# A change to a kernel

A Trainium2 kernel in raw Bass. Each change is traced through the code before it is run; then its result is given, and at the end why.

## The inputs

From the reference program:

~~~python
D_MODEL = 1024
BATCH = 1
SEQ = 2048
DEPTH = 1
DEC_BATCH = 8
DEC_SEQ = 1
PAST_LEN = 8192
PAGE_SIZE = 128
MIX_WIDTH = D_MODEL
ATT_WIDTH = MIX_WIDTH // 2
SSM_WIDTH = MIX_WIDTH - ATT_WIDTH
HEAD_DIM = 64
N_ATT_HEADS = ATT_WIDTH // HEAD_DIM
SSM_GROUP_CH = 16
N_SSM_GROUPS = SSM_WIDTH // SSM_GROUP_CH
SSM_STATE = 64
IN_WIDTH = 3 * ATT_WIDTH + SSM_WIDTH
D_FF = 2816
CONV_W = 3
Q_BLOCK = 128
RMS_EPS = 1e-6
DT_MIN = 1e-3
DT_MAX = 1e-1
SB_BIAS_INIT = -6.0
kernel_name = "hymba_stickbreak_s5_convffn_step"
~~~

The reference program's inputs, by name, type and shape:

~~~text
x_prompt: float32 [1, 2048, 1024]
x_sample: float32 [8, 1, 1024]
cache_k: float32 [1, 640, 128, 8, 64]
cache_v: float32 [1, 640, 128, 8, 64]
state_ssm_re: float32 [1, 8, 32, 64]
state_ssm_im: float32 [1, 8, 32, 64]
state_ffn_conv: float32 [1, 8, 2, 2816]
page_table: int32 [8, 64]
g_pre_mix: float32 [1, 1024]
w_in: float32 [1, 1024, 2048]
sb_bias: float32 [1, 8]
g_att_out: float32 [1, 512]
lam_re: float32 [1, 32, 64]
lam_im: float32 [1, 32, 64]
log_dt: float32 [1, 32]
b_re: float32 [1, 32, 64, 16]
b_im: float32 [1, 32, 64, 16]
c_re: float32 [1, 32, 16, 64]
c_im: float32 [1, 32, 16, 64]
d_skip: float32 [1, 32, 16]
w_glu: float32 [1, 512, 512]
g_ssm_out: float32 [1, 512]
w_out: float32 [1, 1024, 1024]
g_post_mix: float32 [1, 1024]
g_pre_ffn: float32 [1, 1024]
w_gate: float32 [1, 1024, 2816]
w_up: float32 [1, 1024, 2816]
conv_w: float32 [1, 3, 2816]
conv_b: float32 [1, 2816]
w_down: float32 [1, 2816, 1024]
g_post_ffn: float32 [1, 1024]
~~~

## The kernel

This version passes the check below. Parts that the changes do not touch are left out, as marked.

~~~python
import math
from contextlib import ExitStack
import concourse.bass as bass
from concourse import mybir
F32 = mybir.dt.float32
F32R = mybir.dt.float32r
I32 = mybir.dt.int32
ALU = mybir.AluOpType
ACT = mybir.ActivationFunctionType
AX = mybir.AxisListType
P = 128
D = 1024
KD = D // P
T = 2048
NS = 8
NT = T + NS
H, HD = 8, 64
AW = H * HD
QT = AW // P
G, GC, NP = 32, 16, 64
PAIRS = G // 2
L = 8
NC = T // L
FF = 2816
FT = FF // P
# ... lines 26 to 31 stand in the diff
GELU_SET = 11
class Stage:
# ... lines 34 to 40 left out
    def sb(self, name, shape, dt=F32):
        return self.ctx.enter_context(self.nc.sbuf_tensor(f"{self.name}_{name}", shape, dt))
# ... lines 43 to 46 left out
    def sem(self, name):
        self.signals.append(self.nc.alloc_semaphore(name=f"{self.name}_{name}"))
        return self.signals[-1]
    def sems(self, name, n):
        return [self.sem(f"{name}{i}") for i in range(n)]
# ... lines 52 to 63 left out
def project_qku(nc, A, keep, xh, xl):
    with ExitStack() as ctx:
# ... lines 66 to 69 left out
        ktok, kstok = work[:, 0:T].rearrange("p (n c) -> p n c", c=P), work[0:NS, T:T + P]
        k_sb = m.sb("k_sb", [P, NT])
        junk = k_sb[:, 2 * CH:2 * CH + D]
# ... lines 73 to 75 left out
        xg = m.sb("xg", [P, 2, KD, P])
        w = {x: m.sb(f"w{x}", [P, KD, P]) for x in "qku"}
# ... lines 78 to 84 stand in the diff
        normed, turned, gained, x_hi, x_lo = (m.sem(n) for n in ("normed", "turned", "gained", "x_hi", "x_lo"))
        w_hi, w_lo = ({x: m.sem(f"w{x}_{part}") for x in "qku"} for part in ("hi", "lo"))
        w_loaded = {x: m.sem(f"w{x}_loaded") for x in "qku"}
        w_used = m.sem("w_used")
# ... lines 89 to 101 stand in the diff
        def first_evac(x, r):
# ... lines 103 to 108 stand in the diff
                def load_x(t):
                    s, n, _ = place(t)
                    if t >= XS:
                        sp.wait_ge(turned, t - XS + 1)
                    src = x_p[t] if t < LASTX else A["x_sample"].rearrange("b o d -> (b o) d")
# ... lines 114 to 126 left out
                def store_k(i):
                    sp.wait_ge(k_copied, (i + 1) * 5)
                    sp.dma_start(A["k_prompt"][0, 0].rearrange("(n p) h d -> p n (h d)", p=P)[:, :, bass.ds(i * P, P)],
                                 ktok).then_inc(ktok_stored, 16)
                    sp.dma_start(A["k_sample"][0, :, 0].rearrange("b h d -> b (h d)")[:, bass.ds(i * P, P)],
                                 kstok).then_inc(ktok_stored, 16)
# ... lines 133 to 138 stand in the diff
                sp.wait_ge(ktok_stored, 32 * QT)
                for done in (q_stored, k_stored, u_stored):
                    sp.wait_ge(done, 16 * QT)
            @block.gpsimd
            def _(pool):
                pool.memset(ident[:], 0.0).then_inc(consts, 1)
                pool.memset(mhalf[:], -0.5).then_inc(consts, 1)
                pool.memset(eps[:], EPS).then_inc(consts, 1)
                pool.wait_ge(consts, 3)
                pool.affine_select(out=ident[:], in_=ident[:], compare_op=ALU.not_equal, fill=1.0, base=0,
                                   pattern=[[-1, P]], channel_multiplier=1).then_inc(consts, 1)
                for t in range(LASTX + 1):
                    s, n, _ = place(t)
# ... lines 152 to 157 stand in the diff
                    s, n, _ = place(t)
                    act.wait_ge(x_loaded[s], 16 * (t // XS + 1))
                    act.wait_ge(squared, t)
                    act.activation(junk[0:n, :], xt[0:n, s, :], ACT.Square, scale=D ** -0.5,
                                   accum_out=ss[0:n, s, :]).then_inc(squared, 1)
                def high(t):
                    _, n, cols = place(t)
                    act.wait_ge(gained, t + 1)
                    act.activation(xh[:, :, cols], xg[:, t % 2, :, 0:n], ACT.Copy).then_inc(x_hi, 1)
                def split(x, i):
                    act.wait_ge(w_loaded[x], i * 16 + 16)
                    act.activation(wh[x][:], w[x][:], ACT.Copy).then_inc(w_hi[x], 1)
                def first_copy(x, r):
                    o, n = chunk(r)
                    first = r % 2 if r < NCH else T_BANK
                    act.wait_ge(chunk_ready, first_evac(x, r))
                    if x == "q":
                        act.activation(qu_sb[:, o:o + n], bank[:, first, 0:n], ACT.Copy, scale=HD ** -0.5).then_inc(qk_evac, 1)
                    else:
                        if r == 2:
# ... lines 178 to 183 stand in the diff
                for t in range(LASTX + 1):
                    if t + 3 <= LASTX:
# ... lines 186 to 192 left out
                    if s == 1 and r >= 2:
                        first_copy("k", r - 2)
# ... lines 195 to 203 stand in the diff
                        act.wait_ge(chunk_ready, i * 15 + first + tc + 1)
                        act.activation(sb[:, o:o + n], bank[:, tc, 0:n], ACT.Copy, scale=scale).then_inc(qk_evac, 1)
                    act.wait_ge(qk_evac, i * 10 + first + PER)
# ... lines 207 to 209 left out
                def column_tile(i, last, copied):
                    act.wait_ge(u_stored, i * 16)
                    if copied:
                        act.wait_ge(qk_evac, 2 * PER)
# ... lines 214 to 219 left out
                    act.wait_ge(k_turned, i * 5)
                    if copied:
                        store(k_sb, i, k_stored, A["kT"])
                    else:
                        out_copy("k", k_sb, i, PER, k_stored, A["kT"], 1.0)
# ... lines 225 to 230 stand in the diff
                        act.wait_ge(w_used, i * 3 + 3)
                        split("u", i + 1)
                column_tile(0, False, True)
                with act.Fori(1, QT - 1) as i:
                    column_tile(i, False, False)
                column_tile(QT - 1, True, False)
            @block.vector
            def _(dve):
# ... lines 239 to 242 left out
                def gain(t):
                    _, n, _ = place(t)
                    dve.wait_ge(turned, t + 1)
                    if t >= 2:
                        dve.wait_ge(x_lo, t - 1)
# ... lines 248 to 251 left out
                def low(t):
                    _, n, cols = place(t)
                    dve.wait_ge(x_hi, t + 1)
                    dve.tensor_tensor(xl[:, :, cols], xg[:, t % 2, :, 0:n], xh[:, :, cols].bitcast(F32), ALU.subtract
                                      ).then_inc(x_lo, 1)
                def split(x, i):
                    dve.wait_ge(w_hi[x], i + 1)
# ... lines 259 to 264 stand in the diff
                        norm(t + 2)
# ... lines 266 to 270 left out
                low(LASTX)
                u3 = qu_sb[:, 0:T].rearrange("p (t k) -> p t k", t=L)
                def column_tile(i, last):
# ... lines 274 to 277 left out
                    for tc in range(PER):
                        o, n = chunk(tc)
                        dve.wait_ge(chunk_ready, i * 15 + 2 * PER + tc + 1)
                        if tc < NCH:
                            dve.tensor_copy(u3[:, :, tc * (CH // L):(tc + 1) * (CH // L)],
# ... lines 283 to 295 stand in the diff
                with dve.Fori(1, QT - 1) as i:
                    column_tile(i, False)
                column_tile(QT - 1, True)
            @block.tensor
            def _(pe):
                pe.wait_ge(consts, 4)
# ... lines 302 to 311 left out
                def part(x, tc, out, ks):
                    o, n = chunk(tc)
                    for k in ks:
                        for z, (a, t) in enumerate(((wh, xh), (wh, xl), (wl, xh))):
                            last = pe.matmul(out[:, 0:n], a[x][:, k, :], t[:, k, o:o + n],
                                             start=(k == 0 and z == 0), stop=(k == KD - 1 and z == 2))
# ... lines 318 to 331 stand in the diff
                    for s in range(XS):
                        t = XS * (r + 1) + s
                        if t <= LASTX:
                            turn(t)
                        x = "qk"[s // 2]
                        first = r % 2 + (K_BANK if x == "k" else 0)
                        if s % 2 == 0:
                            pe.wait_ge(x_lo, XS * (r + 1))
                            pe.wait_ge(w_lo[x], 1)
                            if r >= 2:
                                pe.wait_ge(qk_evac, first_evac(x, r - 2))
                            part(x, r, bank[:, first, :], range(HALF))
# ... lines 344 to 373 stand in the diff
    b_raw = m.far("b_raw", [P, 2, PAIRS, GC])
# ... lines 375 to 391 left out
    return dict(m=m, raw=raw, c_raw=c_raw, ldt=ldt, b_raw=b_raw, cT=cT, dT=dT, lam=lam, sm=sm, e_base=e_base, ang=ang, cnt=cnt, sc=sc, rho8=rho8, pw=pw, pwd=pwd, bb=bb, CL=CL, tmp=tmp, turn_by=turn_by)
def project_v(nc, A, keep, xh, xl, pre):
    with ExitStack() as ctx:
# ... lines 395 to 398 left out
        v_bank = m.ps("bank", [P, 4, AW])
        bank = m.ps("bank_pre", [P, 3, CH])
        ident = keep["ident"]
# ... lines 402 to 603 left out
        ident = keep["ident"]
# ... lines 605 to 625 left out
        bank = m.ps("bank2", [P, 8, CH])
# ... lines 627 to 905 left out
PP = 2
# ... lines 907 to 913 left out
def stage_attention(nc, A, keep):
# ... lines 915 to 925 left out
    with ExitStack() as ctx:
        m = Stage(nc, ctx, "att")
        ident = keep["ident"]
        NX, NW, NZ = 4, 4, 5
# ... lines 930 to 934 left out
        X = m.sb("X", [P, NX, CH])
        Wt = m.sb("Wt", [P, NW, CH])
        S = m.sb("S", [P, 2, CH])
# ... lines 938 to 944 left out
        one = m.sb("one", [P, 1])
# ... lines 946 to 954 left out
        R = m.sb("R", [P, H, NPG + 1])
# ... lines 956 to 958 left out
        bank = m.ps("bank3", [P, 8, CH])
        O_B, S_B = NZ, 7
        row_loaded, waited = m.sem("row_loaded"), m.sem("waited")
        table_loaded, table_ready = m.sem("table_loaded"), m.sem("table_ready")
        loaded, consts, wide_set = m.sem("loaded3"), m.sem("consts3"), m.sem("wide_set")
# ... lines 964 to 984 left out
        VG = 2 * PP
        QUAD = P // VG
# ... lines 987 to 1014 left out
        with nc.Block() as block:
# ... lines 1016 to 1327 left out
            def _(pe):
# ... lines 1329 to 1360 left out
                def round_(b, steps, first, last_head, rest):
                    for s in steps:
                        if not rest:
# ... lines 1364 to 1372 left out
                            for q, (key, part) in enumerate(((khl, qhh), (kh1, qlb))):
                                mm = pe.matmul(bank[:, s % NZ, o:], key[:, j * P:(j + 1) * P], part[:, c * CH + o:(c + 1) * CH],
                                               start=(q == 0), stop=(q == 1))
                                if q == 0 and diag(s):
                                    pe.matmul(bank[:, s % NZ, o:o + P], ident[:], fillm[:], start=False, stop=False,
                                              skip_group_check=True)
                            mm.then_inc(z_ready, 1)
                        r, u = behind(b, s, LAG, first, rest)
                        if u is not None:
# ... lines 1382 to 1384 left out
                            last = pe.matmul(bank[:, u % NZ, o:], negtri[:], X[:, u % NX, o:], start=False, stop=True,
                                             skip_group_check=True)
                            o2 = o + P if diag(u) else o
                            if o2 < CH:
                                pe.wait_ge(s_part, r * SUMS[-1] + SUMS[u - 1])
                                last = pe.matmul(bank[:, u % NZ, o2:], negones[:], S[:, (u - 1) % 2, o2:], start=False, stop=True,
                                                 skip_group_check=True)
# ... lines 1392 to 1426 left out
def stage_mix(nc, A, keep):
    with ExitStack() as outer:
        mo = Stage(nc, outer, "mix")
        ident, mhalf, eps = keep["ident"], keep["mhalf"], keep["eps"]
        bank = mo.ps("bank", [P, 8, CH])
        woh, wol = mo.sb("woh", [P, KD, D], F32R), mo.sb("wol", [P, KD, D], F32R)
        gm = mo.sb("gm", [P, KD])
        with ExitStack() as ctx:
            m = Stage(nc, ctx, "glu")
            ssT = m.sb("ssT", [P, QT, NT])
            zT = m.sb("zT", [P, QT, NT])
            zh, zl = (m.sb(n, [P, 2, QT, CH], F32R) for n in ("zh", "zl"))
# ... lines 1439 to 1445 stand in the diff
            glu_ready, gate_ready, ss_ready = (m.sem(n) for n in ("glu_ready", "gate_ready", "ss_ready"))
            def chunk(tc):
                return (tc * CH, CH) if tc < NCH else (T, NS)
# ... lines 1449 to 1456 stand in the diff
                    with nc.allow_non_contiguous_dma(reason="gains per partition"):
                        for j, x in enumerate(("g_att_out", "g_ssm_out")):
                            sp.dma_start(gm[:, j * QT:(j + 1) * QT], A[x].rearrange("o (k p) -> p (o k)", p=P)).then_inc(gm_loaded, 16)
                    for k in range(KD):
# ... lines 1461 to 1476 stand in the diff
                            for k in range(QT):
                                for q, (w, z) in enumerate(((wgh, zh), (wgh, zl), (wgl, zh))):
                                    last = pe.matmul(bank[:, i % 4, 0:n], w[:, k, co * P:(co + 1) * P], z[:, tc % 2, k, 0:n],
                                                     start=(k == 0 and q == 0), stop=(k == QT - 1 and q == 2))
                            last.then_inc(glu_ready, 1)
                            i += 1
                @block.scalar
                def _(act):
                    def z_high(tc):
                        o, n = chunk(tc)
                        act.wait_ge(z_loaded[tc], 16)
# ... lines 1488 to 1496 stand in the diff
                        if tc < NCH:
                            z_high(tc + 1)
                        for co in range(QT):
                            act.wait_ge(glu_ready, i + 1)
                            if i >= 2:
                                act.wait_ge(ss_ready, i - 1)
                            act.activation(half[:, i % 2, 0:n], bank[:, i % 4, 0:n], ACT.Sigmoid).then_inc(gate_ready, 1)
                            if tc < NCH and co % 2 == 1:
                                k = i // 2
                                act.wait_ge(wo_scaled, k + 1)
                                act.activation(woh[:, k, :], wo[:, k % 2, :], ACT.Copy).then_inc(wo_hi, 1)
                            i += 1
                @block.vector
# ... lines 1510 to 1521 stand in the diff
                        if tc < NCH:
                            z_low(tc + 1)
                        for co in range(QT):
                            if tc < NCH and co % 2 == 0:
                                k = i // 2
                                dve.wait_ge(gm_loaded, 32)
                                dve.wait_ge(wo_loaded[k % 2], 16 * (k // 2 + 1))
# ... lines 1529 to 1543 left out
        with ExitStack() as ctx:
# ... lines 1545 to 1549 left out
            sq = m.sb("sq", [P, KD, P])
# ... lines 1551 to 1553 left out
            xt = m.sb("xt", [P, 2, KD, P])
            one = m.sb("one", [P, 1])
# ... lines 1556 to 1561 stand in the diff
            y_ready, y_squared, y_scaled = m.sem("y_ready"), m.sem("y_squared"), m.sem("y_scaled")
            x1_ready, x1_squared, xn_ready, turned = m.sem("x1_ready"), m.sem("x1_squared"), m.sem("xn_ready"), m.sem("turned")
            xt_ready = m.sem("xt_ready")
            waited = m.sem("waited")
            x1_stored, xt_stored, one_set = m.sems("x1_stored", 2), m.sems("xt_stored", 2), m.sem("one_set")
            def rows(t):
                return NS if isinstance(t, int) and t == NTL - 1 else P
# ... lines 1569 to 1578 left out
            def before(t, n):
                return not isinstance(t, int) or t < n
            with nc.Block() as block:
# ... lines 1582 to 1621 left out
                def _(pool):
                    pool.memset(one[:], 1.0).then_inc(one_set, 1)
                    def norm(t, s, ready, summed, out, mean, width, done):
                        n = rows(t)
                        v = st[0:n, s]
                        pool.wait_ge(ready, t + 1)
                        pool.tensor_tensor(v[:, out:out + width], v[:, mean:mean + width],
                                           eps[0:n, :].to_broadcast([n, width]), ALU.add).then_inc(summed, 1)
# ... lines 1630 to 1638 stand in the diff
                    tiles(pool, tile)
                @block.scalar
                def _(act):
                    def prepare(t, s):
                        n = rows(t)
# ... lines 1644 to 1646 left out
                        act.activation(sq[:, :, 0:n], mix[:, s, :, 0:n], ACT.Square, scale=AW ** -0.5).then_inc(squared, 1)
# ... lines 1648 to 1719 left out
                    gain(NTL - 1, 0)
                @block.tensor
# ... lines 1722 to 1733 stand in the diff
                        pe.wait_ge(xn_ready, t + 1)
                        if at_least(t, 1):
                            pe.wait_ge(xt_ready, t)
                        for j in range(KD):
                            last = pe.transpose(bank[:, 4 + j // 4, (j % 4) * P:(j % 4) * P + n], xn[0:n, j * P:(j + 1) * P],
# ... lines 1739 to 1745 stand in the diff
                        for j in range(2):
                            if at_least(t, 1):
                                pe.wait_ge(y_ready if j else half_y, t * 2)
                            for c in range(2):
                                for k in range(j * QT, (j + 1) * QT):
                                    for q, (x, w) in enumerate(((mixh, woh), (mixh, wol), (mixl, woh))):
# ... lines 1752 to 1757 stand in the diff
                            turn(t - 1)
                    tiles(pe, tile)
                    turn(NTL - 1)
# ... lines 1761 to 1774 stand in the diff
        xf = stage[:, 2 * KD * P:].rearrange("p (z n) -> p z n", z=2)
        xh, xl = m.sb("xh", [P, KD, CH], F32R), m.sb("xl", [P, KD, CH], F32R)
        wh, wl = m.sb("wh", [P, 2, KD, P], F32R), m.sb("wl", [P, 2, KD, P], F32R)
        wdf = m.sb("wdf", [P, 2, D])
        wdh, wdl = m.sb("wdh", [P, 2, D], F32R), m.sb("wdl", [P, 2, D], F32R)
# ... lines 1780 to 1786 stand in the diff
        small = m.sb("small", [P, 2, NS])
        prm = m.sb("prm", [P, FT, ROWS])
        tails = m.sb("tails", [P, FT, CW - 1 + NS])
        sums = m.sb("sums", [P, 3, D])
        gpost = m.sb("gpost", [P, D])
        st = m.sb("st", [P, TB + 1, 2])
        bank = m.ps("bank", [P, 8, CH])
        G_B, U_B, SD_B, TL_B, S_B = 0, 2, 4, 5, 6
        S_G, S_U = 2 * P, 2 * P + NS
        x1 = (sums[:, 0, :], sums[:, 1, :], wdf[:, 0, :], wdf[:, 1, :])
        fy = (sums[:, 2, :], conv[:].rearrange("p c n -> p (c n)"), sums[:, 2, :], sums[:, 2, :])
        x_slot = (xf[:, 0, :], xf[:, 1, :], wdf[:, 0, 0:CH], wdf[:, 1, 0:CH])
        rows = sums[0:ROWS].rearrange("p k n -> p (k n)")[:, 0:FF]
        last_gates = sums[0:CW - 1 + NS].rearrange("p k n -> p (k n)")[:, 0:FF]
        y_s = gbuf[0:NS, :, CW - 1:]
# ... lines 1802 to 1809 stand in the diff
        wd_hi, wd_lo, wd_used = m.sem("wd_hi"), m.sem("wd_lo"), m.sem("wd_used")
# ... lines 1811 to 1813 left out
        s_made, s_copied, s_ready = m.sem("s_made"), m.sem("s_copied"), m.sem("s_ready")
        s_saved, s_tapped, s_gelu, s_h = m.sem("s_saved"), m.sem("s_tapped"), m.sem("s_gelu"), m.sem("s_h")
        sd_loaded, sd_used, sd_upper, sd_summed, sd_placed = (
            m.sems("sd_loaded", 2), m.sem("sd_used"), m.sem("sd_upper"), m.sem("sd_summed"), m.sem("sd_placed"))
        s_squared, s_mean, s_r, s_scaled, s_y, s_x1, s_stored = (
            m.sem(n) for n in ("s_squared", "s_mean", "s_r", "s_scaled", "s_y", "s_x1", "s_stored"))
        down_ready, squared, mean_ready, r_ready = (m.sem(n) for n in ("down_ready", "squared", "mean_ready", "r_ready"))
        scaled, y_ready, x1_loaded, y_stored = (m.sems(n, TB) for n in ("scaled", "y_ready", "x1_loaded", "y_stored"))
        tails_turned, tails_copied, conv_stored = m.sem("tails_turned"), m.sem("tails_copied"), m.sem("conv_stored")
        waited = m.sem("waited")
# ... lines 1824 to 1845 left out
        with nc.Block() as block:
# ... lines 1847 to 1989 left out
            def _(pe):
# ... lines 1991 to 1994 left out
                def one_block(b, last):
                    def channels(j, f):
# ... lines 1997 to 2002 left out
                        for k in range(KD):
                            if f == 0 and j == 0:
                                pe.wait_ge(x_lo, b * KD + k + 1)
                            for n, (w, x) in enumerate(((wh, xh), (wh, xl), (wl, xh))):
                                mm = pe.matmul(bank[:, first + f % 2, :], w[:, j, k, :], x[:, k, :],
                                               start=(k == 0 and n == 0), stop=(k == KD - 1 and n == 2))
                        mm.then_inc(done, 1)
                    def sample_channels(f):
# ... lines 2011 to 2014 left out
                        if f < 2:
                            pe.wait_ge(scaled[3], b)
                            pe.wait_ge(xs_loaded, 16)
                        else:
                            pe.wait_ge(s_h, f - 1)
                        for j in range(2) if f == 0 else (None,):
                            cols = slice(0, 2 * P) if j is None else slice(j * P, (j + 1) * P)
                            for k in range(KD):
                                q = k % GRP
                                mm = pe.matmul(bank[q * QUAD:(q + 1) * QUAD, S_B + f % 2, cols], xs[:, k, :],
                                               wf[:, :, k, :] if j is None else w0_s[j][:, k, :],
                                               start=(k < GRP), stop=(k >= KD - GRP), skip_group_check=True)
# ... lines 2027 to 2034 stand in the diff
                        mm.then_inc(s_ready, 1)
                    def sample_down(f):
                        if f == 0:
                            pe.wait_ge(scaled[2], b)
                            pe.wait_ge(hs_zeroed, 1)
# ... lines 2040 to 2042 left out
                        for p in range(2):
                            w = wdf[:, p, :] if f < FT - 2 else stage[:, p * D:(p + 1) * D]
                            for c in range(2):
                                q = 2 * p + c
                                mm = pe.matmul(bank[q * QUAD:(q + 1) * QUAD, SD_B, :], hs[:, f + p, :], w[:, c * CH:(c + 1) * CH],
                                               start=(f == 0), stop=(f == FT - 2), skip_group_check=True)
                        mm.then_inc(sd_used, 2)
                    def turn_tails(c):
# ... lines 2051 to 2057 left out
                        for f in range(GRP * c, end):
                            mm = pe.transpose(bank[0:CW - 1 + NS, TL_B, (f % GRP) * P:(f % GRP + 1) * P], tails[:, f, :], ident[:])
# ... lines 2060 to 2072 left out
                    for f in range(FT):
# ... lines 2074 to 2079 left out
                        for t in order:
# ... lines 2081 to 2096 left out
                            for n, (x, w) in enumerate(((hh, wdh), (hh, wdl), (hl, wdh))):
                                for c in range(2):
                                    mm = pe.matmul(bank[:, 2 * t + c, :], x[:, f, cols], w[:, sl, c * CH:(c + 1) * CH],
# ... lines 2100 to 2194 left out
            def _(dve):
                ts, tt, stt = dve.tensor_scalar, dve.tensor_tensor, dve.scalar_tensor_tensor
                def split(j, n):
                    dve.wait_ge(w_hi[j], n + 1)
                    tt(wl[:, j], wf[:, j], wh[:, j].bitcast(F32), ALU.subtract).then_inc(w_lo[j], 1)
                def split_down(b, f):
                    dve.wait_ge(wd_hi, b * FT + f + 1)
                    tt(wdl[:, f % 2, :], wdf[:, f % 2, :], wdh[:, f % 2, :].bitcast(F32), ALU.subtract).then_inc(wd_lo, 1)
                def split_x(b, k):
                    slot = k % 4 if isinstance(b, int) and b == 0 else k % 2
                    dve.wait_ge(x_hi, b * KD + k + 1)
                    tt(xl[:, k, :], x_slot[slot], xh[:, k, :].bitcast(F32), ALU.subtract).then_inc(x_lo, 1)
                split(0, 0)
# ... lines 2208 to 2214 stand in the diff
                dve.wait_ge(tails_zeroed, 1)
                dve.wait_ge(hs_zeroed, 1)
                dve.wait_ge(g_loaded, 16)
                def one_block(b, last):
                    def taps(f, s, g, end):
                        at = bass.ds(f + s, 1)
                        one = lambda x: x[:, at].rearrange("p o n -> p (o n)")
# ... lines 2222 to 2303 left out
def hybrid_layer(nc, A):
    for name, shape in (("qT", [AW, NT]), ("kT", [AW, NT]), ("uT", [AW, NT]), ("zT", [AW, NT]), ("attT", [AW, NT]),
                        ("ssT", [AW, NT]), ("x1", [NT, D]), ("xnT", [D, NT])):
# ... lines 2307 to 2313 stand in the diff
        stage_attention(nc, A, keep)
        stage_mix(nc, A, keep)
        stage_ffn(nc, A, keep)
_INS = ("x_prompt", "x_sample", "cache_k", "cache_v", "state_ssm_re", "state_ssm_im", "state_ffn_conv", "page_table",
        "g_pre_mix", "w_in", "sb_bias", "g_att_out", "lam_re", "lam_im", "log_dt", "b_re", "b_im", "c_re", "c_im", "d_skip",
        "w_glu", "g_ssm_out", "w_out", "g_post_mix", "g_pre_ffn", "w_gate", "w_up", "conv_w", "conv_b", "w_down", "g_post_ffn")
_OUTS = (("y_prompt", (1, T, D)), ("y_sample", (NS, 1, D)),
# ... lines 2321 to 2330 left out
    arrays, A = {}, {}
# ... lines 2332 to 2334 left out
        A[name] = nc.dram_tensor(f"in_{name}_dram", a.shape, mybir.dt.from_np(a.dtype), kind="ExternalInput").ap()
    for name, shape in _OUTS:
        A[name] = nc.dram_tensor(f"out_{name}_dram", shape, F32, kind="ExternalOutput").ap()
# ... lines 2338 to 2340 left out
~~~

## The check

Each version is built for the chip and then run in the instruction-level simulator with its race detector on. The run must end, and the outputs must be finite and agree with the reference within bounds. A version can fail by a data race, a semaphore race, a deadlock, NaN or inf, wrong values, a read of memory that it has not written, or a refusal by the build. The simulator fills memory that was never written with NaN and refuses most reads of bytes that still belong to an earlier tile.

## Change 1, to the kernel above

~~~diff
--- before.py
+++ after.py
@@ -26,6 +26,8 @@
 PAGE = 128
 NPG = 64
 CH = 512
+GRP = 4
+QUAD = P // GRP
 NCH = T // CH
 EPS = 1e-6
 EXP_LN_SET = 6
@@ -78,7 +80,8 @@
         wh, wl = ({x: m.sb(f"w{x}{part}", [P, KD, P], F32R) for x in "qku"} for part in ("h", "l"))
         qu_sb = m.sb("qu_sb", [P, NT])
         bank = m.ps("bank", [P, 8, CH])
-        ident, mhalf, eps = keep["ident"], keep["mhalf"], keep["eps"]
+        s_rows = m.sb("s_rows", [P, 2, P])
+        ident, mhalf, eps, sel = keep["ident"], keep["mhalf"], keep["eps"], keep["sel"]
         x_loaded = m.sems("x_loaded", XS)
         g_loaded = m.sem("g_loaded")
         squared, rms_steps, rms_ready = m.sem("squared"), m.sem("rms_steps"), m.sem("rms_ready")
@@ -89,13 +92,15 @@
         chunk_ready, qk_evac, u_evac = m.sem("chunk_ready"), m.sem("qk_evac"), m.sem("u_evac")
         q_stored, k_stored, u_stored = m.sem("q_stored"), m.sem("k_stored"), m.sem("u_stored")
         k_turned, k_copied, ktok_stored = m.sem("k_turned"), m.sem("k_copied"), m.sem("ktok_stored")
-        consts = m.sem("consts")
+        consts, waited = m.sem("consts"), m.sem("waited")
+        sel_set, s_padded, s_made, s_copied = (m.sem(n) for n in ("sel_set", "s_padded", "s_made", "s_copied"))
         w_in = A["w_in"][0].rearrange("(k p) c -> p k c", p=P)
         w_col = {"q": 0, "k": AW, "u": 3 * AW}
         x_p = A["x_prompt"][0].rearrange("(n p) d -> n p d", p=P)
         LASTX = T // P
         PER = 5
-        K_BANK, T_BANK = 2, 4
+        xs = xg[:, LASTX % 2, :, 0:QUAD]
+        K_BANK, T_BANK, S_BANK = 2, 4, 7
         HALF = KD // 2
         def place(t):
             return (t % XS, P, slice(t * P, (t + 1) * P)) if t < LASTX else (t % XS, NS, slice(T, NT))
@@ -103,6 +108,8 @@
             return (2 * r if r < NCH else 2 * NCH) + (1 if x == "q" else 2)
         def chunk(tc):
             return (tc * CH, CH) if tc < NCH else (T, NS)
+        def sample_cols(n):
+            return slice((n + 1) * P, (n + 2) * P)
         with nc.Block() as block:
             @block.sync
             def _(sp):
@@ -133,6 +140,8 @@
                 with sp.Fori(0, QT - 1) as i:
                     for n, x in enumerate("qku"):
                         sp.wait_ge(w_lo[x], i + 1)
+                        sp.nop().then_inc(waited, 1)
+                        sp.wait_ge(s_made, i * 3 + n + 1)
                         sp.dma_start(w[x][:], w_in[:, :, bass.ds((i + 1) * P + w_col[x], P)]).then_inc(w_loaded[x], 16)
                     store_k(i)
                 store_k(QT - 1)
@@ -152,6 +161,8 @@
                     pool.wait_ge(squared, t + 1)
                     rsqrt_mean(pool, rms_steps, t, rms[0:n, s, :], ss[0:n, s, :], eps[0:n, :], mhalf[0:n, :]
                                ).then_inc(rms_ready, 1)
+                pool.wait_ge(x_lo, LASTX - 1)
+                pool.memset(xg[:, LASTX % 2, :, NS:QUAD], 0.0).then_inc(s_padded, 1)
             @block.scalar
             def _(act):
                 def square(t):
@@ -178,6 +189,9 @@
                             act.wait_ge(squared, LASTX + 1)
                         second = K_BANK + first if r < NCH else T_BANK + 1
                         act.activation(k_sb[:, o:o + n], bank[:, second, 0:n], ACT.Copy).then_inc(qk_evac, 1)
+                def sample_copy(i, n, after=0):
+                    act.wait_ge(s_made, i * 3 + n + 1 + after)
+                    act.activation(s_rows[:, n % 2, :], bank[:, S_BANK, sample_cols(n)], ACT.Copy).then_inc(s_copied, 1)
                 act.wait_ge(consts, 4)
                 for t in range(3):
                     square(t)
@@ -195,9 +209,12 @@
                 first_copy("k", 2)
                 first_copy("q", 3)
                 first_copy("k", 3)
+                sample_copy(0, 0, 1)
+                sample_copy(0, 1)
                 first_copy("q", NCH)
                 first_copy("k", NCH)
                 def out_copy(x, sb, i, first, stored, dram, scale):
+                    sample_copy(i, first // PER)
                     act.wait_ge(stored, i * 16)
                     for tc in range(PER):
                         o, n = chunk(tc)
@@ -225,6 +242,7 @@
                     if not last:
                         act.wait_ge(w_used, i * 3 + 2)
                         split("k", i + 1)
+                    sample_copy(i, 2)
                     act.wait_ge(u_evac, (i + 1) * PER)
                     act.dma_start(A["uT"][bass.ds(i * P, P), :], qu_sb[:]).then_inc(u_stored, 16)
                     if not last:
@@ -259,6 +277,8 @@
                     dve.tensor_tensor(wl[x][:], w[x][:], wh[x][:].bitcast(F32), ALU.subtract).then_inc(w_lo[x], 1)
                 norm(0)
                 norm(1)
+                dve.wait_ge(consts, 4)
+                dve.tensor_reduce(sel[:], ident[:].rearrange("p (g c) -> p c g", g=GRP)[:, 0:NS, :], AX.X, ALU.add).then_inc(sel_set, 1)
                 dve.wait_ge(g_loaded, 16)
                 for t in range(LASTX + 1):
                     if t + 2 <= LASTX:
@@ -283,13 +303,15 @@
                                             bank[:, tc, :].rearrange("p (k t) -> p t k", t=L)).then_inc(u_evac, 1)
                         else:
                             dve.tensor_copy(qu_sb[:, o:o + n], bank[:, tc, 0:n]).then_inc(u_evac, 1)
-                    dve.wait_ge(ktok_stored, i * 32)
-                    for b in range(4):
-                        dve.wait_ge(k_turned, i * 5 + b + 1)
-                        dve.tensor_copy(ktok[:, 4 * b:4 * b + 4, :],
-                                        bank[:, 5 + b % 2, :].rearrange("p (n c) -> p n c", c=P)).then_inc(k_copied, 1)
-                    dve.wait_ge(k_turned, i * 5 + 5)
-                    dve.tensor_copy(kstok, bank[0:NS, 7, 0:P]).then_inc(k_copied, 1)
+                        if tc == 0:
+                            dve.wait_ge(ktok_stored, i * 32)
+                        for b in range(2 * tc, 2 * tc + 2) if tc < 2 else ():
+                            dve.wait_ge(k_turned, i * 5 + b + 1)
+                            dve.tensor_copy(ktok[:, 4 * b:4 * b + 4, :],
+                                            bank[:, 5 + b % 2, :].rearrange("p (n c) -> p n c", c=P)).then_inc(k_copied, 1)
+                        if tc == 1:
+                            dve.wait_ge(k_turned, i * 5 + 5)
+                            dve.tensor_copy(kstok, bank[0:NS, 7, 0:P]).then_inc(k_copied, 1)
                     if not last:
                         split("u", i + 1)
                 column_tile(0, False)
@@ -318,14 +340,27 @@
                     return last
                 def product(x, tc, out):
                     part(x, tc, out, range(KD)).then_inc(chunk_ready, 1)
-                def turn_keys(i):
-                    for b in range(4):
+                def sample_part(x, n):
+                    for k in range(KD):
+                        q = k % GRP
+                        mm = pe.matmul(bank[q * QUAD:(q + 1) * QUAD, S_BANK, sample_cols(n)], xs[:, k, :], w[x][:, k, :],
+                                       start=(k < GRP), stop=(k >= KD - GRP), skip_group_check=True)
+                    mm.then_inc(s_made, 1)
+                def sample_sum(i, n, out):
+                    pe.wait_ge(s_copied, i * 3 + n + 1)
+                    pe.matmul(out[:, 0:NS], s_rows[:, n % 2, :], sel[:], start=True, stop=True).then_inc(chunk_ready, 1)
+                def turn_keys(i, part):
+                    if part == 0:
+                        pe.wait_ge(qk_evac, i * 10 + 2 * PER)
+                    for b in range(2 * part, 2 * part + 2):
                         pe.wait_ge(k_copied, i * 5 if b < 2 else i * 5 + b - 1)
                         for j in range(4):
                             last = pe.transpose(bank[:, 5 + b % 2, j * P:(j + 1) * P],
                                                 k_sb[:, (4 * b + j) * P:(4 * b + j + 1) * P], ident[:])
                         last.then_inc(k_turned, 1)
-                    pe.transpose(bank[0:NS, 7, 0:P], k_sb[:, T:NT], ident[:]).then_inc(k_turned, 1)
+                    if part == 1:
+                        pe.wait_ge(s_copied, i * 3 + 3)
+                        pe.transpose(bank[0:NS, 7, 0:P], k_sb[:, T:NT], ident[:]).then_inc(k_turned, 1)
                 for t in range(XS):
                     turn(t)
                 for r in range(NCH):
@@ -344,30 +379,45 @@
                         else:
                             part(x, r, bank[:, first, :], range(HALF, KD)).then_inc(chunk_ready, 1)
                 pe.wait_ge(x_lo, LASTX + 1)
+                pe.wait_ge(s_padded, 1)
+                pe.wait_ge(sel_set, 1)
                 for n, x in enumerate("qk"):
-                    product(x, NCH, bank[:, T_BANK + n, :])
+                    sample_part(x, n)
+                for n, x in enumerate("qk"):
+                    sample_sum(0, n, bank[:, T_BANK + n, :])
                     pe.wait_ge(chunk_ready, 2 * NCH + n + 1)
                     pe.nop().then_inc(w_used, 1)
                 pe.wait_ge(w_lo["u"], 1)
+                sample_part("u", 2)
                 for tc in range(PER):
                     pe.wait_ge(qk_evac, first_evac("q", NCH) if tc == NCH else first_evac("k", tc) if tc >= K_BANK else first_evac("q", tc + 2))
-                    product("u", tc, bank[:, tc, :])
+                    if tc == NCH:
+                        sample_sum(0, 2, bank[:, tc, :])
+                    else:
+                        product("u", tc, bank[:, tc, :])
+                    if tc < 2:
+                        turn_keys(0, tc)
                 pe.wait_ge(chunk_ready, 3 * PER)
                 pe.nop().then_inc(w_used, 1)
-                pe.wait_ge(qk_evac, 2 * PER)
-                turn_keys(0)
                 with pe.Fori(1, QT) as i:
                     for n, x in enumerate("qku"):
                         pe.wait_ge(w_lo[x], i + 1)
+                        if n == 0:
+                            pe.wait_ge(k_copied, i * 5)
+                        sample_part(x, n)
                         for tc in range(PER):
                             if n == 0:
                                 pe.wait_ge(u_evac, i * PER)
                             else:
                                 pe.wait_ge(qk_evac, i * 10 + (n - 1) * PER + tc + 1)
-                            product(x, tc, bank[:, tc, :])
+                            if tc == NCH:
+                                sample_sum(i, n, bank[:, tc, :])
+                            else:
+                                product(x, tc, bank[:, tc, :])
+                            if n == 2 and tc < 2:
+                                turn_keys(i, tc)
                         pe.wait_ge(chunk_ready, i * 15 + (n + 1) * PER)
                         pe.nop().then_inc(w_used, 1)
-                    turn_keys(i)
 def ssm_tables(nc, ctx):
     m = Stage(nc, ctx, "pre")
     ldt = m.far("ldt", [PAIRS, 2])
@@ -1439,7 +1489,8 @@
             wo = m.sb("wo", [P, 2, D])
             wg, wgh, wgl = m.sb("wg", [P, QT, AW]), m.sb("wgh", [P, QT, AW], F32R), m.sb("wgl", [P, QT, AW], F32R)
             half = m.sb("half", [P, 2, CH])
-            z_loaded, wg_loaded, wo_loaded = m.sems("z_loaded", NCH + 1), m.sem("wg_loaded"), m.sems("wo_loaded", 2)
+            z_loaded, wg_loaded, wo_loaded = m.sems("z_loaded", NCH + 1), m.sems("wg_loaded", QT), m.sems("wo_loaded", 2)
+            z0_loaded, z0_hi, z0_lo = m.sems("z0_loaded", QT), m.sem("z0_hi"), m.sem("z0_lo")
             gm_loaded = m.sem("gm_loaded")
             ss_stored, wg_hi, wg_lo, z_hi, z_lo = (m.sem(n) for n in ("ss_stored", "wg_hi", "wg_lo", "z_hi", "z_lo"))
             wo_scaled, wo_hi, wo_lo = m.sem("wo_scaled"), m.sem("wo_hi"), m.sem("wo_lo")
@@ -1449,8 +1500,10 @@
             with nc.Block() as block:
                 @block.sync
                 def _(sp):
-                    sp.dma_start(wg[:], A["w_glu"][0].rearrange("(k p) c -> p k c", p=P)).then_inc(wg_loaded, 16)
-                    for tc in range(NCH + 1):
+                    for k in range(QT):
+                        sp.dma_start(wg[:, k, :], A["w_glu"][0, k * P:(k + 1) * P, :]).then_inc(wg_loaded[k], 16)
+                        sp.dma_start(zT[:, k, 0:CH], A["zT"][k * P:(k + 1) * P, 0:CH]).then_inc(z0_loaded[k], 16)
+                    for tc in range(1, NCH + 1):
                         o, n = chunk(tc)
                         sp.dma_start(zT[:, :, o:o + n], A["zT"].rearrange("(k p) n -> p k n", p=P)[:, :, o:o + n]
                                      ).then_inc(z_loaded[tc], 16)
@@ -1461,16 +1514,27 @@
                         if k >= 2:
                             sp.wait_ge(wo_lo, k - 1)
                         sp.dma_start(wo[:, k % 2, :], A["w_out"][0, k * P:(k + 1) * P, :]).then_inc(wo_loaded[k % 2], 16)
+                    for co in range(QT):
+                        sp.wait_ge(ss_ready, QT * (NCH - 1) + co + 1)
+                        sp.dma_start(A["ssT"][co * P:(co + 1) * P, 0:T], ssT[:, co, 0:T]).then_inc(ss_stored, 16)
                     sp.wait_ge(ss_ready, QT * (NCH + 1))
-                    sp.dma_start(A["ssT"].rearrange("(j p) n -> p j n", p=P), ssT[:]).then_inc(ss_stored, 16)
-                    sp.wait_ge(ss_stored, 16)
+                    sp.dma_start(A["ssT"].rearrange("(j p) n -> p j n", p=P)[:, :, T:NT], ssT[:, :, T:NT]).then_inc(ss_stored, 16)
+                    sp.wait_ge(ss_stored, 16 * (QT + 1))
                 @block.tensor
                 def _(pe):
-                    pe.wait_ge(wg_lo, 1)
-                    i = 0
-                    for tc in range(NCH + 1):
+                    for k in range(QT):
+                        pe.wait_ge(wg_lo, k + 1)
+                        pe.wait_ge(z0_lo, k + 1)
+                        for co in range(QT):
+                            for q, (w, z) in enumerate(((wgh, zh), (wgh, zl), (wgl, zh))):
+                                last = pe.matmul(bank[:, co, :], w[:, k, co * P:(co + 1) * P], z[:, 0, k, :],
+                                                 start=(k == 0 and q == 0), stop=(k == QT - 1 and q == 2))
+                            if k == QT - 1:
+                                last.then_inc(glu_ready, 1)
+                    i = QT
+                    for tc in range(1, NCH + 1):
                         o, n = chunk(tc)
-                        pe.wait_ge(z_lo, tc + 1)
+                        pe.wait_ge(z_lo, tc)
                         for co in range(QT):
                             if i >= 4:
                                 pe.wait_ge(gate_ready, i - 3)
@@ -1488,9 +1552,11 @@
                         if tc >= 2:
                             act.wait_ge(glu_ready, (tc - 1) * QT)
                         act.activation(zh[:, tc % 2, :, 0:n], zT[:, :, o:o + n], ACT.Copy).then_inc(z_hi, 1)
-                    act.wait_ge(wg_loaded, 16)
-                    act.activation(wgh[:], wg[:], ACT.Copy).then_inc(wg_hi, 1)
-                    z_high(0)
+                    for k in range(QT):
+                        act.wait_ge(wg_loaded[k], 16)
+                        act.activation(wgh[:, k, :], wg[:, k, :], ACT.Copy).then_inc(wg_hi, 1)
+                        act.wait_ge(z0_loaded[k], 16)
+                        act.activation(zh[:, 0, k, :], zT[:, k, 0:CH], ACT.Copy).then_inc(z0_hi, 1)
                     i = 0
                     for tc in range(NCH + 1):
                         o, n = chunk(tc)
@@ -1510,12 +1576,14 @@
                 def _(dve):
                     def z_low(tc):
                         o, n = chunk(tc)
-                        dve.wait_ge(z_hi, tc + 1)
+                        dve.wait_ge(z_hi, tc)
                         dve.tensor_tensor(zl[:, tc % 2, :, 0:n], zT[:, :, o:o + n], zh[:, tc % 2, :, 0:n].bitcast(F32), ALU.subtract
                                           ).then_inc(z_lo, 1)
-                    dve.wait_ge(wg_hi, 1)
-                    dve.tensor_tensor(wgl[:], wg[:], wgh[:].bitcast(F32), ALU.subtract).then_inc(wg_lo, 1)
-                    z_low(0)
+                    for k in range(QT):
+                        dve.wait_ge(wg_hi, k + 1)
+                        dve.tensor_tensor(wgl[:, k, :], wg[:, k, :], wgh[:, k, :].bitcast(F32), ALU.subtract).then_inc(wg_lo, 1)
+                        dve.wait_ge(z0_hi, k + 1)
+                        dve.tensor_tensor(zl[:, 0, k, :], zT[:, k, 0:CH], zh[:, 0, k, :].bitcast(F32), ALU.subtract).then_inc(z0_lo, 1)
                     i = 0
                     for tc in range(NCH + 1):
                         o, n = chunk(tc)
@@ -1556,6 +1624,7 @@
             st = m.sb("st", [P, 2, 8])
             g_loaded, mix_loaded, x_loaded = m.sem("g_loaded"), m.sems("mix_loaded", 2), m.sems("x_loaded", 2)
             squared, sums_ready, sums_copied = m.sem("squared"), m.sem("sums_ready"), m.sem("sums_copied")
+            halved, folded = m.sem("halved"), m.sem("folded")
             r_sum, ry_sum, rx_sum, r_ready, ry_ready, rx_ready = (
                 m.sem(n) for n in ("r_sum", "ry_sum", "rx_sum", "r_ready", "ry_ready", "rx_ready"))
             mix_hi, mix_lo, mixed, half_y = m.sem("mix_hi"), m.sem("mix_lo"), m.sem("mixed"), m.sem("half_y")
@@ -1630,9 +1699,18 @@
                         pool.wait_ge(summed, t + 1)
                         pool.tensor_tensor(v[:, out:out + width], v[:, out:out + width],
                                            mhalf[0:n, :].to_broadcast([n, width]), ALU.pow).then_inc(done, 1)
+                    def fold(t):
+                        n = rows(t)
+                        part = sq[:].rearrange("p (j k) t -> p j k t", k=QT)
+                        pool.wait_ge(squared, t + 1)
+                        pool.tensor_tensor(part[:, :, 0:2, 0:n], part[:, :, 0:2, 0:n], part[:, :, 2:4, 0:n], ALU.add).then_inc(halved, 1)
+                        pool.wait_ge(halved, t + 1)
+                        pool.tensor_tensor(part[:, :, 0, 0:n], part[:, :, 0, 0:n], part[:, :, 1, 0:n], ALU.add).then_inc(folded, 1)
+                    fold(0)
                     norm(0, 0, sums_copied, r_sum, 2, 0, 2, r_ready)
                     def tile(t, s):
                         if before(t, NTL - 1):
+                            fold(t + 1)
                             norm(t + 1, 1 - s, sums_copied, r_sum, 2, 0, 2, r_ready)
                         norm(t, s, y_squared, ry_sum, 5, 4, 1, ry_ready)
                         norm(t, s, x1_squared, rx_sum, 7, 6, 1, rx_ready)
@@ -1722,12 +1800,11 @@
                 def _(pe):
                     def sums(t):
                         n = rows(t)
-                        pe.wait_ge(squared, t + 1)
+                        pe.wait_ge(folded, t + 1)
                         if at_least(t, 1):
                             pe.wait_ge(sums_copied, t)
                         for j in range(2):
-                            for k in range(QT):
-                                last = pe.matmul(bank[0:n, 7, j:j + 1], sq[:, j * QT + k, 0:n], one[:], start=(k == 0), stop=(k == QT - 1))
+                            last = pe.matmul(bank[0:n, 7, j:j + 1], sq[:, j * QT, 0:n], one[:], start=True, stop=True)
                         last.then_inc(sums_ready, 1)
                     def turn(t):
                         n = rows(t)
@@ -1739,7 +1816,6 @@
                                                 ident[0:n, 0:n])
                         last.then_inc(turned, 1)
                     pe.wait_ge(one_set, 1)
-                    sums(0)
                     def tile(t, s):
                         n = rows(t)
                         pe.wait_ge(mix_lo, t + 1)
@@ -1752,6 +1828,8 @@
                                         last = pe.matmul(bank[0:n, 2 * j + c, :], x[:, s, k, 0:n], w[:, k, c * CH:(c + 1) * CH],
                                                          start=(k == j * QT and q == 0), stop=(k == j * QT + QT - 1 and q == 2))
                             last.then_inc(mixed, 1)
+                            if j == 0 and isinstance(t, int) and t == 0:
+                                sums(t)
                         if before(t, NTL - 1):
                             sums(t + 1)
                         if at_least(t, 1):
@@ -1761,14 +1839,12 @@
 def stage_ffn(nc, A, keep):
     with ExitStack() as ctx:
         m = Stage(nc, ctx, "ffn")
-        ident, mhalf, eps = keep["ident"], keep["mhalf"], keep["eps"]
+        ident, mhalf, eps, sel = keep["ident"], keep["mhalf"], keep["eps"], keep["sel"]
         BL = NCH
         TB = CH // P
         CW = 3
         ROWS = NS * (CW - 1) + CW + 1
         TAP, BIAS = NS * (CW - 1), ROWS - 1
-        GRP = 4
-        QUAD = P // GRP
         LASTB = BL - 1
         stage = m.sb("stage", [P, 2 * KD * P + 2 * CH])
         wf = stage[:, 0:2 * KD * P].rearrange("p (j k c) -> p j k c", j=2, k=KD)
@@ -1780,7 +1856,6 @@
         hh, hl = m.sb("hh", [P, FT, CH], F32R), m.sb("hl", [P, FT, CH], F32R)
         hs = m.sb("hs", [P, FT, QUAD])
         xs = m.sb("xs", [P, KD, QUAD])
-        sel = m.sb("sel", [P, NS])
         gbuf = m.sb("gbuf", [P, 2, CW - 1 + CH])
         conv = m.sb("conv", [P, 2, CH])
         s_rows = m.sb("s_rows", [P, 2, 2, P])
@@ -1802,8 +1877,7 @@
         x1_s = stage[0:NS, 0:D]
         w0_s = [x.rearrange("p (k c) -> p k c", k=KD) for x in (stage[:, 2 * KD * P:], sums[:, 0, :])]
         rows_loaded, g_loaded, w0_loaded = m.sem("rows_loaded"), m.sem("g_loaded"), m.sem("w0_loaded")
-        tails_zeroed, hs_zeroed, xs_zeroed, xs_loaded, sel_set = (
-            m.sem(n) for n in ("tails_zeroed", "hs_zeroed", "xs_zeroed", "xs_loaded", "sel_set"))
+        tails_zeroed, hs_zeroed, xs_zeroed, xs_loaded = (m.sem(n) for n in ("tails_zeroed", "hs_zeroed", "xs_zeroed", "xs_loaded"))
         rows_turned, prm_ready = m.sem("rows_turned"), m.sem("prm_ready")
         x_loaded, w_loaded, wd_loaded = m.sems("x_loaded", 4), m.sems("w_loaded", 2), m.sems("wd_loaded", 2)
         x_hi, x_lo, w_hi, w_lo = m.sem("x_hi"), m.sem("x_lo"), m.sems("w_hi", 2), m.sems("w_lo", 2)
@@ -2027,8 +2101,6 @@
                         mm.then_inc(s_made, 1)
                     def turn_samples(f):
                         pe.wait_ge(s_copied, f + 1)
-                        if f == 0:
-                            pe.wait_ge(sel_set, 1)
                         for q in range(2):
                             mm = pe.matmul(bank[:, S_B + f % 2, S_G + q * NS:S_G + (q + 1) * NS], s_rows[:, f % 2, q, :],
                                            sel[:], start=True, stop=True, skip_group_check=True)
@@ -2208,7 +2280,6 @@
                 for k in range(KD):
                     split_x(0, k)
                 split(1, 0)
-                dve.tensor_reduce(sel[:], ident[:].rearrange("p (g c) -> p c g", g=GRP)[:, 0:NS, :], AX.X, ALU.add).then_inc(sel_set, 1)
                 dve.wait_ge(rows_turned, FT)
                 dve.tensor_copy(prm[:], bank[:, S_B, 0:FT * ROWS].rearrange("p (f r) -> p f r", r=ROWS)).then_inc(prm_ready, 1)
                 dve.wait_ge(prm_ready, 1)
@@ -2307,7 +2378,7 @@
         A[name] = nc.dram_tensor(name + "_dram", shape, F32).ap()
     with ExitStack() as ctx:
         m = Stage(nc, ctx, "kept")
-        keep = dict(ident=m.sb("ident", [P, P]), mhalf=m.sb("mhalf", [P, 1]), eps=m.sb("eps", [P, 1]))
+        keep = dict(ident=m.sb("ident", [P, P]), mhalf=m.sb("mhalf", [P, 1]), eps=m.sb("eps", [P, 1]), sel=m.sb("sel", [P, NS]))
         with ExitStack() as later:
             pre = stage_project(nc, A, keep, later)
             stage_ssm(nc, A, keep, pre)
~~~

### Trace

Step 1. The hunks, in order.
- GRP=4 and QUAD=32 become global.
- project_qku: new `s_rows` [P,2,P], shared `sel`, semaphores waited, sel_set, s_padded, s_made, s_copied; `xs` is a view of `xg` slot 0; S_BANK=7; `sample_cols`.
- sp: a nop and an s_made wait before the reload of `w`.
- pool: memset of `xg` columns 8:32.
- ACT: `sample_copy`. DVE: `sel` reduce, key copies moved into the tc loop.
- PE: `sample_part`, `sample_sum`, split `turn_keys`.
- GLU: per-k loads and splits, k-outer matmuls for tile 0, the ssT store in five pieces.
- Mix: pool `fold`, one `sums` matmul per j, sums(0) moved.
- FFN: `sel` and its wait removed; `sel` goes to `keep`.

Step 2. Is the pad safe? LASTX=16, so the slot is 0. Pool waits x_lo >= 15, which low(14) gives; low(14) follows high(14), so slot 0's whole-width use is over. Tile 16 takes only columns 0:8 (n=8). PE waits x_lo 17 and s_padded 1 before reading 0:32. All 32 columns are written, and no 17th tile follows.

Step 3. Arithmetic of the sample path. For k=0..3, `start` is true on quadrants 0..3, and k=4..7 adds to the same quadrants. The zero region is bank x quadrant, so the four groups are independent. The column ranges are 128:256, 256:384 and 384:512, inside one bank. Each group finishes before the next starts. `sel[p,c]` sums ident over g, which is 1 when p = 32g+c. Then s_rows.T @ sel is [128 channels, 8 tokens], as the old product gave. Rows 8..31 of each quadrant are zero. Raw `w` and gained `xg` are the exact values that the high/low split stood for.

Step 4. Bank 7 in tile 0. PE makes q and k (s_made 2). ACT's `sample_copy(0, 0, 1)` waits s_made 2, so no PE write to bank 7 overlaps it. The next PE write there, u's, comes after sample_sum(0,1), which waits s_copied 2. The key transpose to columns 0:128 waits s_copied 3. DVE reads after k_turned 5. In tile 1 PE waits k_copied 5 before sample_part q.

Step 5. Tiles i=1..3. sample_part k follows sample_sum(i,0), which waited 3i+1; u follows the wait on 3i+2; the transpose waits 3i+3. For i=3 these are 10, 11 and 12, the total of four tiles of three.

Step 6. Can `s_rows` be overwritten too soon? Slot 0 serves n=0 and n=2. sample_copy(i,2) waits s_made 3i+3, raised by a matmul issued after sample_sum(i,0). sample_copy(i,0) waits 3i+1, raised after sample_sum(i-1,2). The Trainium skill states that matmuls start and complete in program order, so the readers are done.

Step 7. `w` reload. sp waits w_lo[x] i+1 (DVE and, before it, ACT have read) and s_made 3i+n+1 (PE has read). For i=0 these are 1, 2, 3; for i=2 they are 7, 8, 9. The nop only counts `waited`, which nobody waits on.

Step 8. Banks 4 to 6. sample_sum(0,0) writes bank 4 after x_lo 17, so the x transposes are consumed. ACT reads bank 4 at chunk_ready 9 and bank 5 at 10. turn_keys(0,0) waits qk_evac 10 before bank 5. u's tc=4 waits qk_evac 9 before bank 4. In a later tile qk_evac 10i+10 means all of k_sb is written.

Step 9. Does the moved key work close a cycle? PE: u tc0, turn b=0,1, u tc1, then b=2 waits k_copied 5i+1 and b=3 waits 5i+2. DVE: u0, copies b=0,1, u1, copies b=2,3, then the fifth. Neither asks for something behind its partner's block. The fifth transpose needs ACT's sample_copy(i,2). ACT reaches it after split k(i+1), which needs w_used 3i+2 and a reload that needs s_made 3i+2; PE has passed both. sp gets there because store_k(i-1) needs only k_copied 5i. If DVE's hidden lines 274-277 hold the q and k splits, ACT supplies those without DVE's u work. No cycle shows.

Step 10. Space in project. xh+xl 131,584; wh+wl 24,576; w 12,288; xg 8,192; qu_sb+k_sb 16,448; `work`, if four x tiles, 16,384; s_rows 1,024; ident 512; sel 32: total 211,040 bytes. With small columns this is under about 208 KiB by under 2 KiB. The `work` line is left out, as is the placement of `far` tensors, so the total cannot be fixed exactly.

Step 11. GLU tile 0. PE waits wg_lo k+1 and z0_lo k+1, then writes banks 0..3, one open group per bank. glu_ready reaches 1..4 at k=3. Tile 1 starts at i=4 and waits z_lo 1; z_high(1) and z_low(1) give z_hi 1 and z_lo 1, matching `wait_ge(z_hi, tc)`. z_high(2) waits glu_ready 4 before reusing slot 0. All five z tiles have a load; z_loaded[0] is merely unused.

Step 12. ssT stores. ss_ready 12+co+1 is tile 3, channel block co: 13..16. DVE then writes only T:NT, disjoint from 0:T. The tail waits 20, and the final wait is 16*5=80, the sum of five stores.

Step 13. fold. Pool waits squared t+1, adds blocks 2,3 into 0,1, waits halved, adds 1 into 0. PE reads block j*4 after folded t+1. Each Q7 core stays on its own partitions, and all operands are SBUF. ACT's overwrite of `sq` is guarded by hidden lines; any wait on sums_ready covers the fold by the chain folded, PE, sums_ready.

Step 14. sums(0) now follows PE's wait on mix_lo 1. Could mix_lo 1 need sums_copied 1? The DVE lines are left out. mix_lo splits the mix tile and arithmetically needs no sum, but its place relative to the sum copy is not printed. Pool's norm(0) waits sums_copied 1 after fold(0), so it does not hold back folded 1. The test `isinstance(t, int) and t == 0` needs a peeled first tile; `turn(t - 1)` guarded by at_least(t, 1) indicates one. Each sums matmul is a complete group, so the second start loses nothing.

Step 15. `sel` in the FFN. It is written in project after consts 4, PE there waits sel_set, and `keep` outlives every stage. The attention stage has its own local QUAD = P // VG, so the global does not disturb it.

Step 16. No fault is met in the printed lines. The riskiest new access is bank 7, shared by PE, ACT and DVE; `pe.wait_ge(k_copied, i * 5)` and the s_copied waits close it. What remains open is the hidden DVE order around sums(0) and the small SBUF margin. The forecast is a pass.

Verdict before the run: it passes the check (chance of passing: 79 in 100).

### Result

The version passed the check. It also gave the right result on a Trainium2 chip.

## Why change 1 passed

A near version failed with a data race:

~~~text
PsumBankConflict: PSUM bank conflict (core 0): PE WRITE(mix_bank) and the earlier DVE READ(mix_bank) both use PSUM bank 7, partitions 0-31, and nothing orders them: the earlier instruction is DVE instruction #1661 and engine PE is only synchronized with DVE instructions through #1658.
Prior Instruction I-12880 : DVE TensorTensor wait:S[norm_sums_ready]>=3 out=[dt.float32@norm_st_set:[[16, 128], [1, 2]]] in=[dt.float32@mix_bank_set+3584:[[4096, 128], [1, 2]], dt.float32@norm_one_set:[[1, 128], [0, 2]]] op=AluOpType.mult  update:S[norm_sums_copied]++1
[cut]
~~~

From that version to this one:

~~~diff
--- before.py
+++ after.py
@@ -1829,5 +1829,5 @@
                                                          start=(k == j * QT and q == 0), stop=(k == j * QT + QT - 1 and q == 2))
                             last.then_inc(mixed, 1)
-                            if j == 0 and before(t, 1):
+                            if j == 0 and isinstance(t, int) and t == 0:
                                 sums(t)
                         if before(t, NTL - 1):
~~~

The place that could most easily have broken is bank 7 in the mix stage. PE writes two sum columns there per tile and DVE reads them. The handshake assumes one `sums` call per tile: `sums(t)` waits `sums_copied` at t, and DVE's next read waits `sums_ready`.

The passing line `if j == 0 and isinstance(t, int) and t == 0:` emits the early call only for the first tile. Every later tile gets its sums from `sums(t + 1)`, so sums(2) can write only after DVE has copied sums(1).

The near version used `before(t, 1)`, and `before` returns `not isinstance(t, int) or t < n`, which is true for every symbolic loop index. Inside the loop, tile 2 then ran sums(2) a second time and raised `sums_ready` to 4. DVE instruction #1661, with `wait:S[norm_sums_ready]>=3`, could start on the third count, which the first sums(2), in tile 1, gave. PE's second sums(2) waited only `sums_copied` 2, and that read's own increment is the third. The message gives the DVE read, bank 7 and the missing order; it does not identify the PE write, so sums(2) is the likely partner.

The code gives the counts. The Trainium skill gives the hazard: TensorE writing and VectorE reading one bank and quadrant together is a PSUM_COLLISION.

The trace in hindsight. The forecast was right. Step 14 came nearest: it saw that the `isinstance` test limits `sums(0)` to a peeled first tile, but it never counted `sums_ready` increments against DVE's waits, which is what the near version broke. Recounted: 211,040 bytes, `ss_ready` 13 to 16, `ss_stored` 80, and `qk_evac` 9 and 10 all hold.

The result settles two open doubts: the space in step 10 sufficed, and `mix_lo` did not hang on `sums_copied` in step 14. Step 10 guessed the `work` tile, step 13 relied on hidden waits guarding `sq`, and steps 9 and 14 on hidden DVE order.

To carry over. When a call moves into a body shared by peeled tiles and a symbolic loop, evaluate its guard for the symbolic index too, then count the semaphore increments per tile against the reader's waits. A helper that returns true for any non-integer index does not select the first tile.
